# A change to a kernel

A Trainium2 kernel in Tile. Each change is traced through the code before it is run; then its result is given, and at the end why.

## The inputs

From the reference program:

~~~python
D_MODEL = 1024
BATCH = 1
SEQ = 256
DEPTH = 2
D_FF = 2816
CONV_K = 4
SSM_EXPAND = 2
SSM_INNER = SSM_EXPAND * D_MODEL
SSM_HEAD_DIM = 64
SSM_HEADS = SSM_INNER // SSM_HEAD_DIM
SSM_GROUPS = 4
SSM_STATE = 128
SSM_CONV_DIM = SSM_INNER + 2 * SSM_GROUPS * SSM_STATE
SSM_CHUNK = 128
DN_HEADS = 8
DN_HEAD_K = 128
DN_HEAD_V = 128
DN_K_DIM = DN_HEADS * DN_HEAD_K
DN_V_DIM = DN_HEADS * DN_HEAD_V
DN_CONV_DIM = 2 * DN_K_DIM + DN_V_DIM
DN_CHUNK = 64
IN_SPLIT_SIZES = (SSM_INNER, SSM_CONV_DIM, SSM_HEADS,
                  DN_CONV_DIM, DN_V_DIM, DN_HEADS, DN_HEADS,
                  D_MODEL, D_MODEL)
IN_DIM = sum(IN_SPLIT_SIZES)
EPS = 1e-6
kernel_name = "hybrid_ssd_gdn_macaron_trunk"
_drawn_inputs = setup_inputs
def setup_inputs(seed: int = 0) -> dict:
    key = jax.random.key(seed)
    k = jax.random.split(key, 23)
    f32 = jnp.float32
    def dense(kk, shape, fan_in):
        return jax.random.normal(kk, shape, f32) * fan_in ** -0.5
    def gain(kk, shape):
        return 1.0 + 0.02 * jax.random.normal(kk, shape, f32)
    def dt_bias(kk, shape):
        u = jax.random.uniform(kk, shape, f32)
        dt = jnp.exp(u * (math.log(0.1) - math.log(1e-3)) + math.log(1e-3))
        return dt + jnp.log(-jnp.expm1(-dt))
    def a_log(kk, shape):
        return jnp.log(jax.random.uniform(kk, shape, f32, 1.0, 16.0))
    L = DEPTH
    return {
        "x": jax.random.normal(k[0], (BATCH, SEQ, D_MODEL), f32),
        "ffn1_norm": gain(k[1], (L, D_MODEL)),
        "ffn1_w_in": dense(k[2], (L, D_MODEL, 2 * D_FF), D_MODEL),
        "ffn1_w_out": dense(k[3], (L, D_FF, D_MODEL), D_FF),
        "mix_norm": gain(k[4], (L, D_MODEL)),
        "w_in": dense(k[5], (L, D_MODEL, IN_DIM), D_MODEL),
        "ssm_conv_w": dense(k[6], (L, CONV_K, SSM_CONV_DIM), CONV_K),
        "ssm_conv_b": 0.02 * jax.random.normal(k[7], (L, SSM_CONV_DIM), f32),
        "ssm_dt_bias": dt_bias(k[8], (L, SSM_HEADS)),
        "ssm_a_log": a_log(k[9], (L, SSM_HEADS)),
        "ssm_d": 1.0 + 0.1 * jax.random.normal(k[10], (L, SSM_HEADS), f32),
        "ssm_norm": gain(k[11], (L, SSM_INNER)),
        "ssm_w_branch": dense(k[12], (L, SSM_INNER, D_MODEL), SSM_INNER),
        "dn_conv_w": dense(k[13], (L, CONV_K, DN_CONV_DIM), CONV_K),
        "dn_dt_bias": dt_bias(k[14], (L, DN_HEADS)),
        "dn_a_log": a_log(k[15], (L, DN_HEADS)),
        "dn_norm": gain(k[16], (L, DN_HEAD_V)),
        "dn_w_branch": dense(k[17], (L, DN_V_DIM, D_MODEL), DN_V_DIM),
        "w_out": dense(k[18], (L, D_MODEL, D_MODEL), D_MODEL),
        "ffn2_norm": gain(k[19], (L, D_MODEL)),
        "ffn2_w_in": dense(k[20], (L, D_MODEL, 2 * D_FF), D_MODEL),
        "ffn2_w_out": dense(k[21], (L, D_FF, D_MODEL), D_FF),
        "final_norm": gain(k[22], (D_MODEL,)),
    }
def setup_inputs(seed=0):
    import zlib
    import numpy as np
    out = dict(_drawn_inputs(seed))
    spreads = {}
    factors = {'ffn1_norm': 3.879,
     'ssm_conv_b': 2.948,
     'ssm_norm': 17.561,
     'dn_norm': 29.208,
     'ffn2_norm': 5.748,
     'final_norm': 7.957}
    for name, (base, spread) in spreads.items():
        noise = np.random.default_rng([zlib.crc32(name.encode()), seed]).standard_normal(out[name].shape)
        drawn = base * np.exp(spread * noise) if base else spread * noise
        out[name] = __import__('jax').numpy.asarray(drawn.astype(out[name].dtype))
    for name, factor in factors.items():
        out[name] = (out[name] * factor).astype(out[name].dtype)
    return out
~~~

## The kernel

This version passes the check below. Parts that the changes do not touch are left out, as marked.

~~~python
from contextlib import ExitStack
import concourse.bass as bass
import concourse.tile as tile
from concourse import mybir
from concourse._compat import with_exitstack
F32 = mybir.dt.float32
F32R = mybir.dt.float32r
I32 = mybir.dt.int32
AF = mybir.ActivationFunctionType
ALU = mybir.AluOpType
AX = mybir.AxisListType
PSUM = bass.MemoryType.PSUM
DRAM = bass.MemoryType.DRAM
P = 128
D = 1024
S = 256
DEPTH = 2
FF = 2816
EPS = 1e-6
KT = D // P
FC = FF // 256
GS = 4
LPW = 48 * 5 + 16 + 1
RPW = 112
CW = 7 * P
PRI = 400
NRAW = 5
NSPL = 5
START = 2
PLACES = 6 * [40]
TURN = (17, 19)
FFN = "f" + 8 * "c" + "A" + 4 * "c" + "A" + 4 * "c" + "A" + 2 * "c" + "A" + 2 * "c" + "BdBBBddddd"
PAIRS = [(1, 2), (3, 4), (5, 6), (7, 8)]
DIRECT = [0, 1, 18, 19, 20, 21]
ORDER = """
z20 s z10 z11 s z21 s M k1 k0 q1 k2 k3 K1 K0 q3 q0 K3 K2 v0 q2 I Q0 I Q3 I z30 v1 z31 Q2 v2 V0 I v3
V1 I V3 I Q1 V2 d0 R R R b3 R b2 b0 R b1 R d2 R x00 R d1 x01 R d3 R R P R g100 g101 D0 S0 x10 T0 D1
x11 g110 g111 S1 x20 T1 o x21 N D2 y S2 D3 x30 x31 T2 g000 g010 g001 S3 g011 T3
""".split()
@with_exitstack
def trunk_kernel(ctx, tc, x, wst, wsm, norms, lpar, rpar, cst, out):
    nc = tc.nc
    V, A, G, PE = nc.vector, nc.scalar, nc.gpsimd, nc.tensor
    cpool = ctx.enter_context(tc.tile_pool(name="cpool", bufs=1))
    wpool = ctx.enter_context(tc.tile_pool(name="wpool", bufs=1))
    slots = ctx.enter_context(tc.tile_pool(name="slots", bufs=1))
    s2 = ctx.enter_context(tc.tile_pool(name="s2", bufs=9))
    sm = ctx.enter_context(tc.tile_pool(name="sm", bufs=1))
    accp = ctx.enter_context(tc.tile_pool(name="accp", bufs=4, space=PSUM))
    trp = ctx.enter_context(tc.tile_pool(name="trp", bufs=4, space=PSUM))
    dram = ctx.enter_context(tc.tile_pool(name="dram", bufs=2, space=DRAM))
    def act(o, i, func=AF.Copy, **kw):
        return A.activation(out=o, in_=i, func=func, **kw)
    def tt(o, a, b, op):
        return V.tensor_tensor(out=o, in0=a, in1=b, op=op)
    def stt(o, a, s, b, op0, op1):
        return V.scalar_tensor_tensor(out=o, in0=a, scalar=s, in1=b, op0=op0, op1=op1)
    def ts(o, a, s1, op0, sc2=None, op1=None):
        if op1 is None:
            return V.tensor_scalar(out=o, in0=a, scalar1=s1, scalar2=None, op0=op0)
        return V.tensor_scalar(out=o, in0=a, scalar1=s1, scalar2=sc2, op0=op0, op1=op1)
    def f(ap):
        return ap.bitcast(F32)
    def tmp2(name):
        return s2.tile([P, 512], F32, tag="s2", name=name)
    def trb(name):
        return trp.tile([P, 512], F32, tag="tr", name=name)
    def accb(name):
        return accp.tile([P, 512], F32, tag="acc", name=name)
    def small(shape, name, bufs=2):
        return sm.tile(shape, F32, tag=name, name=name, bufs=bufs)
    n_dram = 2 * wst.shape[0]
    mix = (n_dram - 2 * DEPTH * (4 * FC + 22)) // DEPTH
    plan, stream = [], []
    def plan_plain(j, n):
        for i in range(j, j + n):
            stream.append(("w", i))
            plan.append(("d", [len(stream) - 1], len(stream)))
        return j + n
    def plan_ffn(j):
        o, j2, held = j + 4 * FC, j + 4 * FC + 22, []
        for kind in FFN:
            if kind in "fc":
                j = plan_plain(j, 4 if kind == "f" else 2)
            elif kind == "d":
                o = plan_plain(o, 1)
            elif kind == "A":
                y = len(stream)
                stream.extend([("y", o), ("w", o + 1), ("w", o + 2)])
                plan.append(("q0", (y, y, y + 1), y + 2))
                plan.append(("q1", (y, y + 1, y + 2), y + 3))
                plan.append(("q2", (y + 1, y, y + 2), y + 3))
                plan.append(("q3", (y, o + 3), y + 3))
                held.append((y, o + 2))
                o += 4
            else:
                y, b22 = held.pop(0)
                stream.append(("w", b22))
                plan.append(("q4", (len(stream) - 1,), len(stream)))
                stream.append(("w", b22 + 1))
                plan.append(("q5", (len(stream) - 1,), len(stream)))
                plan.append(("q6", (y,), len(stream)))
        return j2
    j0 = 0
    for _ in range(DEPTH):
        j0 = plan_ffn(plan_plain(plan_ffn(j0), mix))
    assert j0 == n_dram
    n_raw = len(stream)
    limit = []
    for _, _, need in plan:
        m, room = need, NRAW
        while m < n_raw:
            room -= stream[m][0] == "w"
            if not room:
                break
            m += 1
        limit.append(m)
    n_forms = len(plan)
    state = {"loaded": 0, "prepped": 0, "taken": 0, "last": None, "hold": False, "behind": {}, "late": {}, "first": 0, "turns": {}, "first_chunk": False, "cap": n_forms}
    raws, halves = {}, {}
    def tile_of(i):
        return wst[i // 2, :, (i % 2) * 1024 :][:, 0:1024]
    def add_to(r, i):
        G.dma_start(out=r[:], in_=tile_of(i), accum_op=ALU.add)
    def load(j):
        kind, i = stream[j][:2]
        if kind == "+":
            add_to(raws[stream[j][2]], i)
            return
        if kind == "y":
            r = slots.tile([P, 1024], F32, tag=f"y{state['first']}", name="wsum")
            state["first"] = (state["first"] + 1) % 4
        else:
            r = wpool.tile([P, 1024], F32, tag="wraw", name="wraw", bufs=NRAW)
        with ExitStack() as behind:
            if kind != "w":
                behind.enter_context(tc.issue_after(state["last"].ins))
            state["last"] = nc.sync.dma_start(r[:], tile_of(i))
        raws[j] = r
    def prep(i):
        kind, js, _ = plan[i]
        hi = wpool.tile([P, 1024], F32R, tag="whi", name="whi", bufs=NSPL)
        lo = wpool.tile([P, 1024], F32R, tag="wlo", name="wlo", bufs=NSPL)
        r = raws[js[0]]
        with ExitStack() as behind:
            for ins in state["behind"].pop(i, ()):
                behind.enter_context(tc.issue_after(ins))
            state["whi"] = act(hi[:], r[:])
            if kind in ("q1", "q2"):
                to, by = (raws[k][:] for k in js[1:])
                tt(to, to, by, ALU.add)
            if i in state["late"]:
                behind.enter_context(tc.issue_after(state["late"].pop(i).ins))
            tt(lo[:], r[:], f(hi[:]), ALU.subtract)
        if kind == "q0":
            tt(r[:], r[:], raws[js[2]][:], ALU.add)
        elif kind == "q3":
            add_to(r, js[1])
        for k in {"q0": (), "q1": (), "q2": js[::2], "q3": ()}.get(kind, (js[0],)):
            raws.pop(k)
        halves[i] = (hi, lo)
    def ahead(key, n, fn):
        while state[key] < n:
            fn(state[key])
            state[key] += 1
    def take():
        j = state["taken"]
        state["taken"] = j + 1
        ahead("loaded", limit[min(j + NSPL, n_forms) - 1], load)
        ahead("prepped", min(j + 1 if state["hold"] else j + NSPL, n_forms, state["cap"]), prep)
        return halves.pop(j)
    def rsqrt(o, v, shape):
        state["pow"] = G.tensor_tensor(out=o, in0=v, in1=mhalf[:, 0:1].to_broadcast(shape), op=ALU.pow)
    def norm_vec(i):
        nw = cpool.tile([P, D], F32, tag="nw", name="nw")
        with tc.issue_after(state["last"].ins):
            nc.sync.dma_start(nw[:], norms[i].partition_broadcast(P))
        return [nw[:, n * 512 : (n + 1) * 512] for n in range(2)]
    h = cpool.tile([P, 2, D], F32, name="h")
    cs = cpool.tile([P, CW], F32, name="cs")
    row = slots.tile([1, D], F32, tag="y0", name="row")
    nc.scalar.dma_start(row[:], norms[0:1, :])
    nc.scalar.dma_start(cs[:, 0:P], cst[:, 0:P])
    for t in range(2):
        for n in range(2):
            nc.sync.dma_start(
                h[:, t, n * 512 : (n + 1) * 512], x[t * P : (t + 1) * P, n * 512 : (n + 1) * 512]
            )
    ahead("loaded", 4, load)
    nc.sync.dma_start(cs[:, P:CW], cst[:, P:CW])
    ident = cs[:, 0:P]
    U = cs[:, P : 2 * P]
    UU = cs[:, P : 3 * P]
    LIMN = cs[:, 3 * P : 3 * P + 64]
    LIMT = cs[:, 3 * P + 64 : 4 * P]
    SEL = [cs[:, 4 * P : 5 * P], cs[:, 5 * P : 6 * P]]
    LAST = cs[:, 6 * P : 7 * P]
    mhalf = cpool.tile([P, 1], F32, name="mhalf")
    V.memset(mhalf[:], -0.5)
    one = cpool.tile([1, P], F32, name="one")
    V.memset(one[:], 1.0)
    nw0 = [trb("nw0")[:] for _ in range(2)]
    for n in range(2):
        PE.matmul(nw0[n], one[:], row[:, n * 512 : (n + 1) * 512], start=True, stop=True)
    Y = [cpool.tile([P, 512], F32, name=f"Y{i}") for i in range(2)]
    for y in Y:
        G.memset(y[:], 0.0)
    uW = cpool.tile([P, KT * 2 * S + 64], F32R, name="uW")
    uT = uTh = uTl = None
    places = list(PLACES)
    def place_input():
        nonlocal uT, uTh, uTl
        o = places.pop(0)
        uT = uW[:, o : o + KT * 2 * S].rearrange("p (k o t) -> p k o t", k=KT, o=2)
        uTh, uTl = uT[:, :, 0], uT[:, :, 1]
    def rstd_of(t):
        ss = small([P, 2], "ss")
        for n in range(2):
            junk = tmp2("junk")
            state["square"] = act(junk[:], h[:, t, n * 512 : (n + 1) * 512], AF.Square, scale=1.0 / 32.0, accum_out=ss[:, n : n + 1])
        z = small([P, 2], "zz")
        ts(z[:, 0:1], ss[:, 0:1], ss[:, 1:2], ALU.add, EPS, ALU.add)
        rsqrt(z[:, 1:2], z[:, 0:1], [P, 1])
        return z[:, 1:2]
# ... lines 225 to 231 left out
        def turn(n):
            bank = trb("hnT")
            for k in range(4):
                PE.transpose(bank[:, k * P : (k + 1) * P], hns[n][:, k * P : (k + 1) * P], ident)
            oh = uTh[:, 4 * n : 4 * n + 4, t * P : (t + 1) * P]
            ol = uTl[:, 4 * n : 4 * n + 4, t * P : (t + 1) * P]
            bv = bank[:].rearrange("p (k t) -> p k t", k=4)
            return [act(oh, bv), tt(ol, bv, f(oh), ALU.subtract)]
# ... lines 240 to 242 left out
        with tc.high_priority(offset=PRI):
# ... lines 244 to 279 left out
    def mm3(ps, lh, ll, rh, rl, start, stop):
        PE.matmul(ps, lh, rh, start=start, stop=False)
        PE.matmul(ps, lh, rl, start=False, stop=False)
        return PE.matmul(ps, ll, rh, start=False, stop=stop)
    def mm3w(ps, wh, wl, mh, ml, start, stop, cut=False):
        PE.matmul(ps, wh, mh, start=start, stop=False)
        if cut:
            PE.matmul(ps[:, :P], wh, ml[:, :P], start=False, stop=False)
            PE.matmul(ps[:, P:], wh, ml[:, P:], start=False, stop=False)
        else:
            PE.matmul(ps, wh, ml, start=False, stop=False)
        PE.matmul(ps, wl, mh, start=False, stop=stop)
# ... lines 292 to 317 left out
    def chan_chunk(ps, cut=False):
# ... lines 319 to 335 left out
    def out_chunks(ps, stat, ks, last, group=1, split=False, first=None):
# ... lines 337 to 360 left out
    def residual(po, nw):
        def add(t):
            banks = [(po[t][n][:], n * 512) for n in range(2)]
            if nw is None and t == 1:
                banks.append((po[2][:, 0:256], 768))
            for bank, c0 in banks:
                hv = h[:, t, c0 : c0 + bank.shape[-1]]
                ins = stt(hv, bank, 0.5, hv, ALU.mult, ALU.add)
            return ins
        if nw is None:
            return add
        norm_in(nw, add)
    def close(po, stat, n_k, nw):
        out_chunks(po, stat, list(range(2)), n_k - 1, group=2)
        out_chunks(po, stat, list(range(2, n_k - NSPL)), n_k - 1)
        state["hold"] = True
        out_chunks(po, stat, list(range(n_k - NSPL, n_k)), n_k - 1, group=NSPL, split=nw is None)
        return residual(po, nw)
    def block_products(todo, begin, end):
        for bank, st, prs in todo:
            wh, wl = take()
            for i, p in enumerate(prs):
                sh, sl = st(p)
                c = slice(i * 512, (i + 1) * 512)
                mm3(bank[:], sh, sl, wh[:, c], wl[:, c], begin and i == 0, end and i == 1)
# ... lines 386 to 388 left out
        def onto(o, u):
            G.dma_start(out=o, in_=u[:], accum_op=ALU.add)
# ... lines 391 to 401 left out
    def close_blocks(po, stat, sums, pb, nw):
        direct, joined, n = list(DIRECT), join(pb), 0
        rest = FFN[FFN.rindex("c") + 1 :]
        for kind in rest[: len(rest) - NSPL]:
# ... lines 406 to 419 left out
        if nw is None:
            po.append(trb("tail"))
        out_chunks(po, stat, direct, direct[-1], group=NSPL, split=nw is None, first=False)
        return residual(po, nw)
    def ffn(nxt):
        gh = [slots.tile([P, 8, S], F32R, tag=t_, name="gh") for t_ in ("sA", "sB", "sC")]
        gl = [slots.tile([P, 8, S], F32R, tag=t_, name="gl") for t_ in ("sD", "sE", "sF")]
        bsa = slots.tile([P, 2, 2, 3, P], F32R, tag="sG", name="bsa")
        bsb = slots.tile([P, 16, P], F32R, tag="sH", name="bsb")
        bsc = slots.tile([P, 4, 2, P], F32R, tag="sI", name="bsc")
        bsd = s2.tile([P, 2, 2, P], F32R, tag="s2", name="bsd")
        bsb3 = bsb[:, 0:12].rearrange("p (i o j) t -> p i o j t", i=2, o=2)
        bsb1 = bsb[:, 12:16].rearrange("p (i o) t -> p i o t", i=2)
        def sums(p, j):
            q, i = (p - 1) // 2, (p - 1) % 2
            if j < 3:
                b = (bsa[:], bsb3)[q % 2]
                return b[:, i, 0, j, :], b[:, i, 1, j, :]
            b = (bsc[:, 0:2], bsc[:, 2:4], bsb1, bsd[:])[q]
            return b[:, i, 0, :], b[:, i, 1, :]
# ... lines 440 to 455 left out
        def split(k0, bv):
            oh = gh[k0 // 8][:, k0 % 8 : k0 % 8 + 2, :]
            ol = gl[k0 // 8][:, k0 % 8 : k0 % 8 + 2, :]
            act(oh, bv)
            tt(ol, bv, f(oh), ALU.subtract)
        def stat(k, t):
            return (gh[k // 8][:, k % 8, t * P : (t + 1) * P], gl[k // 8][:, k % 8, t * P : (t + 1) * P])
        ps = [accb("f0"), accb("f1")]
# ... lines 464 to 471 left out
        for c in range(FC - 1):
            g2 = tmp2("g2")
            for a in range(2):
# ... lines 475 to 477 left out
                sg = s2.tile([P, S], F32, tag="ca", name="sg", bufs=2)
# ... lines 479 to 504 left out
    def mixer(l, nxt):
        with tc.issue_after(state["last"].ins):
            wsr = slots.tile([P, KT, 48], F32, tag="y3", name="wsr")
            nc.sync.dma_start(wsr[:], wsm[l])
            rp = cpool.tile([P, RPW], F32, tag="rp", name="rp")
            nc.sync.dma_start(rp[:], rpar[l].partition_broadcast(P))
            lp = cpool.tile([P, LPW], F32, tag="lp", name="lp")
# ... lines 512 to 519 left out
        def tok_unit(key, part, done):
            if part != 1:
                open_[key] = [accb("t0"), accb("t1")]
            tok_chunk(open_[key], range(KT) if part is None else range(4 * part, 4 * part + 4))
            if part != 0:
                for t in range(2):
                    done(t, open_[key][t])
        def z_unit(g, part):
            if part != 1:
                yz[g] = slots.tile([P, 2, 512], F32, tag=f"y{g}", name="yz")
            tok_unit(("z", g), part, lambda t, ps: act(yz[g][:, t, :], ps[:], AF.Silu))
        def conv(ps, ti, dest, bias):
            cp = lp[:, 5 * ti : 5 * ti + 5]
            ca = s2.tile([P, S], F32, tag="ca", name="ca", bufs=2)
            if bias:
                act(ca[:], ps, AF.Identity, scale=cp[:, 3:4], bias=cp[:, 4:5])
            else:
                act(ca[:], ps, AF.Copy, scale=cp[:, 3:4])
            for j in range(1, 4):
                stt(ca[:, j:], ps[:, : S - j], cp[:, 3 - j : 4 - j], ca[:, j:], ALU.mult, ALU.add)
            act(dest, ca[:].rearrange("p (c i) -> p c i", c=4), AF.Silu)
        z_unit(0, None)
        wsc = cpool.tile([P, KT, 2, 48], F32R, tag="wsc", name="wsc")
# ... lines 543 to 550 left out
        rows = sm.tile([40, 2, P], F32, tag="rows", name="rows", bufs=1)
        rdram = dram.tile([40, S], F32, tag="rdram", name="rdram")
        gbt = []
        def scalars():
# ... lines 555 to 562 left out
            smT = s2.tile([96, S], F32, tag="s2", name="smT")
# ... lines 564 to 572 left out
            scr = s2.tile([P, 5, 2, 40], F32, tag="s2", name="scr")
            xb, ax, z, s_, q_ = (scr[:, i] for i in range(5))
            tt(xb, pv[:, :, 0:40], rp[:, None, 0:40].to_broadcast([P, 2, 40]), ALU.add)
            act(dq[:, :, 8:16], pv[:, :, 40:48], AF.Tanh, scale=0.5)
# ... lines 577 to 579 left out
            with tc.issue_after(act(z, ax, AF.Exp, scale=-1.0).ins):
                act(ea[:], alog, AF.Exp)
            ts(s_, z, 2.0, ALU.add)
            V.reciprocal(out=s_, in_=s_)
            tt(s_, s_, z, ALU.mult)
            tt(q_, s_, s_, ALU.mult)
            ts(z, q_, 1.0 / 15.0, ALU.mult)
            for d_ in (13.0, 11.0, 9.0, 7.0, 5.0, 3.0):
                stt(z, z, 1.0 / d_, q_, ALU.add, ALU.mult)
            stt(z, z, 1.0, s_, ALU.add, ALU.mult)
            ts(ax, xb, 0.0, ALU.max)
            stt(sp[:], z, 2.0, ax, ALU.mult, ALU.add)
# ... lines 592 to 616 left out
        kP = slots.tile([P, 4, 4, 2, 64], F32, tag="sA", name="kP")
        qP = slots.tile([P, 4, 4, 2, 64], F32, tag="sB", name="qP")
        Q = slots.tile([P, 16, P], F32, tag="sC", name="Q")
        AT = slots.tile([P, 16, P], F32, tag="sD", name="AT")
        T = slots.tile([P, 16, P], F32, tag="sE", name="T")
        TT = slots.tile([P, 16, P], F32, tag="sF", name="TT")
# ... lines 623 to 625 left out
        dT = slots.tile([P, 16, 64], F32, tag="sI", name="dT")
        dN = slots.tile([P, 16, 64], F32, tag="y3", name="dN")
        kd = slots.tile([P, 3, 4, P], F32, tag="sG", name="kd")
        vb = slots.tile([P, 4, 4, P], F32, tag="sH", name="vb")
# ... lines 630 to 637 left out
        def masks():
            for hp in range(4):
                gb = s2.tile([P, 2, 4, 64], F32, tag="s2", name="gb")
# ... lines 641 to 667 left out
        def turned(src, hp):
            bank = trb("turned")
            for c in range(4):
                PE.transpose(bank[:, c * P : (c + 1) * P], src[:, hp, c].rearrange("p a i -> p (a i)"), ident)
            nb = small([P, 4], "nb")
            junk = tmp2("x2")
            for c in range(4):
                sl = slice(c * P, (c + 1) * P)
                act(junk[:, sl], bank[:, sl], AF.Square, accum_out=nb[:, c : c + 1])
            return bank, nb
        def own(bank, x, y, hp):
            for c in range(4):
                for a in range(2):
                    PE.matmul(
                        bank[64 * a : 64 * a + 64, c * 64 : (c + 1) * 64], x[:, hp, c, a, :], y[:, hp, c, a, :],
                        start=True, stop=True,
                    )
        qev = {}
        def k_unit(hp):
# ... lines 687 to 690 left out
            def rest():
# ... lines 692 to 699 left out
                kk = s2.tile([P, 4, 64], F32, tag="s2", name="kk")
# ... lines 701 to 716 left out
            def rest():
                _, nb = turned(qP, hp)
                ts(oe[:, hp], nb[:], EPS, ALU.add, EPS * 128.0, ALU.mult)
                qkb = trb("qkb")
                own(qkb, kP, qP, hp)
                for a in range(2):
                    rows_ = slice(64 * a, 64 * a + 64)
                    qk = qkb[rows_, 0:256].rearrange("p (c i) -> p c i", c=4)
                    tt(AT[rows_, 4 * hp : 4 * hp + 4, rows_], dT[rows_, 4 * hp : 4 * hp + 4], qk, ALU.mult)
                yield
            return rest()
        def v_unit(hp):
            ps = accb("vv")
            chan_chunk(ps, hp == 2)
            vP = s2.tile([P, 4, 2, 64], F32, tag="s2", name="vP")
            for a in range(2):
                conv(ps[:, a * S : (a + 1) * S], 16 + 2 * hp + a, vP[:, :, a, :], False)
            def rest():
                vtb = trb("vtb")
                for c in range(4):
                    PE.transpose(vtb[:, c * P : (c + 1) * P], vP[:, c].rearrange("p a i -> p (a i)"), ident)
                for c in range(4):
                    act(vb[:, c, hp, :], vtb[:, c * P : (c + 1) * P], scale=c2[:, hp, c : c + 1])
                yield
            return rest()
        def invert():
            dq1 = dram.tile([P, 16, 16], F32, tag="dq1", name="dq1")
            dq2 = dram.tile([P, 2, 16, 16], F32, tag="dq2", name="dq2")
# ... lines 745 to 747 left out
            X = s2.tile([P, 16, 16], F32, tag="s2", name="X")
            X2 = s2.tile([P, 2, 16, 16], F32, tag="s2", name="X2")
# ... lines 750 to 768 left out
            def half_mm(bank, i, lhsT, rhs, w=64):
                for r in (0, 64):
                    PE.matmul(bank[r : r + 64, i * w : (i + 1) * w], lhsT[:, r : r + 64], rhs, start=True, stop=True)
# ... lines 772 to 820 left out
        def recur():
            St = slots.tile([P, 2, 4, P], F32, tag="sI", name="St")
            for c in range(4):
                if c > 0:
                    ksb = trb("ksb")
                    qsb = trb("qsb")
                    for src, bank in ((kP, ksb), (qP, qsb)):
                        for hp in range(4):
                            for a in range(2):
                                PE.matmul(
                                    bank[64 * a : 64 * a + 64, hp * P : (hp + 1) * P],
                                    src[:, hp, c, a, :], St[:, a, hp, :], start=True, stop=True,
                                )
                    rh = tmp2("rh")
                    os_ = tmp2("os")
                    for hp in range(4):
                        stt(
                            rh[:, hp * P : (hp + 1) * P], ksb[:, hp * P : (hp + 1) * P], c3n[:, hp, c : c + 1],
                            vb[:, c, hp, :], ALU.mult, ALU.add,
                        )
                    for hp in range(4):
                        act(os_[:, hp * P : (hp + 1) * P], qsb[:, hp * P : (hp + 1) * P], scale=eG[:, hp, c : c + 1])
                    rv = rh[:]
                    yield
                else:
                    rv = vb[:, 0].rearrange("p h d -> p (h d)")
                vnb = trb("vnb")
                for hp in range(4):
                    PE.matmul(vnb[:, hp * P : (hp + 1) * P], TT[:, 4 * hp + c, :], rv[:, hp * P : (hp + 1) * P], start=True, stop=True)
                vn = tmp2("vn")
                act(vn[:], vnb[:])
                yield
                if c < 3:
                    sbk = [trb("sb0"), trb("sb1")]
                    for hp in range(4):
                        for a in range(2):
                            PE.matmul(
                                sbk[a][:, hp * P : (hp + 1) * P],
                                kd[64 * a : 64 * a + 64, c, hp, :], vn[64 * a : 64 * a + 64, hp * P : (hp + 1) * P],
                                start=True, stop=True,
                            )
                    for a in range(2):
                        if c == 0:
                            act(St[:, a].rearrange("p h d -> p (h d)"), sbk[a][:])
                        else:
                            for hp in range(4):
                                sv = sbk[a][:, hp * P : (hp + 1) * P]
                                stt(St[:, a, hp, :], St[:, a, hp, :], egl[:, 2 * hp + a, c : c + 1], sv, ALU.mult, ALU.add)
                ob = trb("ob")
                for hp in range(4):
                    PE.matmul(ob[:, hp * P : (hp + 1) * P], AT[:, 4 * hp + c, :], vn[:, hp * P : (hp + 1) * P], start=True, stop=True)
                ov = vb[:, c].rearrange("p h d -> p (h d)")
                if c > 0:
                    tt(ov, ob[:], os_[:], ALU.add)
                else:
                    act(ov, ob[:])
                o2 = tmp2("o2")
                act(o2[:], ov, AF.Square)
                so = small([P, 4], "so")
                V.tensor_reduce(out=so[:], in_=o2[:].rearrange("p (h d) -> p h d", h=4), axis=AX.X, op=ALU.add)
                stt(so[:], so[:], 1.0 / 128.0, oe[:, :, c], ALU.mult, ALU.add)
                rsqrt(so4[:, c], so[:], [P, 4])
                yield
                tt(vb[:, c], vb[:, c], so4[:, c, :, None].to_broadcast([P, 4, P]), ALU.mult)
        def drain(g):
            for _ in g:
                pass
        def zd_unit(hp):
            ps = accb("zd")
            chan_chunk(ps)
            act(late["zdT"][:, 2 * hp : 2 * hp + 2, :].rearrange("p h t -> p (h t)"), ps[:], AF.Silu)
        def bc_unit(i, dst):
            ps = accb("bc")
            chan_chunk(ps)
            for a in range(2):
                conv(ps[:, a * S : (a + 1) * S], 24 + 2 * i + a, dst[:, 2 * i + a].rearrange("p (c i) -> p c i", c=4), True)
        late = {}
        def bcm(i):
            if "BC" not in late:
                late["BC"] = slots.tile([P, 8, S], F32, tag="sC", name="BC")
            bc_unit(i, late["BC"])
        def zdm(i):
            if "zdT" not in late:
                late["zdT"] = slots.tile([P, 8, S], F32, tag="sE", name="zdT")
            zd_unit(i)
        def ssd_pre():
            BT, CT = late["BC"][:, 0:4], late["BC"][:, 4:8]
            cbt = slots.tile([P, 3 * GS, P], F32, tag="sF", name="cbt")
            late["cbx"] = cbx = cbt[:, 2 * GS :]
            late["cbm"] = cbm = cbt[:, : 2 * GS].rearrange("p (g t) l -> p g t l", g=GS)
            for g in range(GS):
                cbb = trb("cbb")
                PE.matmul(cbb[:, 0 : 2 * P], BT[:, g, 0:P], CT[:, g, :], start=True, stop=True)
                PE.matmul(cbb[:, 2 * P : 3 * P], BT[:, g, P : 2 * P], CT[:, g, P : 2 * P], start=True, stop=True)
                tt(
                    cbm[:, g],
                    cbb[:].rearrange("p (t o l) -> p t o l", t=2, o=2)[:, :, 0, :],
                    U[:, None, :].to_broadcast([P, 2, P]),
                    ALU.mult,
                )
                act(cbx[:, g], cbb[:, P : 2 * P])
            yield
        xsT = {}
        decs = {}
        def decay(g):
            dc = slots.tile([P, 8, 2, P], F32, tag=("sA", "sB")[g % 2], name="dc")
            nc.sync.dma_start(
                dc[:].rearrange("p h t l -> p (h t l)"),
                rdram[8 * g : 8 * g + 8].rearrange("a b -> (a b)").partition_broadcast(P),
            )
            tt(
                dc[:], dc[:],
                ac[:, :, 8 * g : 8 * g + 8].rearrange("p t h -> p h t")[:, :, :, None].to_broadcast([P, 8, 2, P]),
                ALU.subtract,
            )
            dv = dc[:].rearrange("p h t l -> p (h t l)")
            ts(dv, dv, 0.0, ALU.min)
            act(dv, dv, AF.Exp)
            tt(dc[:], dc[:], late["cbm"][:, g, None].to_broadcast([P, 8, 2, P]), ALU.mult)
            decs[g] = dc
        def xs_unit(g, i):
            if i == 0:
                xsT[g] = slots.tile([P, 4, S], F32, tag=("sG", "sI")[g % 2], name="xsT")
            ps = accb("xs")
            chan_chunk(ps, (g, i) == (2, 0))
            for a in range(2):
                conv(
                    ps[:, a * S : (a + 1) * S], 32 + 4 * g + 2 * i + a,
                    xsT[g][:, 2 * i + a].rearrange("p (c i) -> p c i", c=4), True,
                )
        def ssd(g):
            dc = decs[g]
            hs = slice(8 * g, 8 * g + 8)
            def bc8(ap):
                return ap[:, :, None].to_broadcast([P, 8, 64])
            def v8(ap):
                return ap.rearrange("p (h d) -> p h d", h=8)
            xd, xt = [], []
            for t in range(2):
                xb_ = trb("xsb")
                for k in range(4):
                    PE.transpose(xb_[:, k * P : (k + 1) * P], xsT[g][:, k, t * P : (t + 1) * P], ident)
                d1 = tmp2("xD")
                d2 = tmp2("xdt")
                tt(v8(d1[:]), v8(xb_[:]), bc8(dsk[:, hs]), ALU.mult)
                tt(v8(d2[:]), v8(xb_[:]), bc8(sp[:, t, hs]), ALU.mult)
                xd.append(d1)
                xt.append(d2)
            xe = tmp2("xe")
            tt(v8(xe[:]), v8(xt[0][:]), bc8(dE[:, hs]), ALU.mult)
            yield
            for t in range(2):
                yb = trb("ydb")
                for hh in range(8):
                    for r in (0, 64):
                        PE.matmul(
                            yb[r : r + 64, hh * 64 : (hh + 1) * 64], dc[:, hh, t, r : r + 64],
                            xt[t][:, hh * 64 : (hh + 1) * 64], start=True, stop=True,
                        )
                tt(xd[t][:], xd[t][:], yb[:], ALU.add)
            yob = trb("yob")
            PE.matmul(yob[:], late["cbx"][:, g, :], xe[:], start=True, stop=True)
            yo = tmp2("yo")
            tt(v8(yo[:]), v8(yob[:]), bc8(eA[:, hs]), ALU.mult)
            tt(xd[1][:], xd[1][:], yo[:], ALU.add)
            ss = small([P, 2], "sss")
            for t in range(2):
                yv = yz[g][:, t, :]
                tt(yv, yv, xd[t][:], ALU.mult)
                jk = tmp2("jk")
                act(jk[:], yv, AF.Square, accum_out=ss[:, t : t + 1])
            ts(ss[:], ss[:], 1.0 / 512.0, ALU.mult, EPS, ALU.add)
            rr = small([P, 2], "srr")
            rsqrt(rr[:], ss[:], [P, 2])
            for t in range(2):
                yv = yz[g][:, t, :]
                act(yv, yv, scale=rr[:, t : t + 1])
            yield
        tg = {}
        def gate(s_, n, part):
            if s_ not in tg:
                tg[s_] = slots.tile([P, 2, D], F32, tag=("sA", "sD")[s_], name="tg")
            v = tg[s_][:, :, n * 512 : (n + 1) * 512]
            tok_unit(("g", s_, n), part, lambda t, ps: act(v[:, t, :], ps[:], AF.Tanh, scale=0.5))
        brT = {}
        def dn_T(hp):
            bank = trb("oT")
            bv = bank[:].rearrange("p (a c i) -> p a c i", a=2, c=4)
            for c in range(4):
                PE.transpose(bv[:, :, c, :], vb[:, c, hp, :], ident)
            og = tmp2("og")
            stt(og[:], bank[:], dnw, late["zdT"][:, 2 * hp : 2 * hp + 2, :].rearrange("p h t -> p (h t)"), ALU.mult, ALU.mult)
            oh = s2.tile([P, 2, S], F32R, tag="s2", name="bh")
            ol = s2.tile([P, 2, S], F32R, tag="s2", name="bl")
            act(oh[:].rearrange("p a t -> p (a t)"), og[:])
            tt(ol[:].rearrange("p a t -> p (a t)"), og[:], f(oh[:]).rearrange("p a t -> p (a t)"), ALU.subtract)
            brT[("d", hp)] = (oh, ol)
        def ss_T(j):
            bank = trb("yT")
            g, k0 = j // 2, (j % 2) * 2
            for k in range(2):
                for t in range(2):
                    c0 = (k0 + k) * P
                    PE.transpose(bank[:, k * S + t * P : k * S + (t + 1) * P], yz[g][:, t, c0 : c0 + P], ident)
            oh = s2.tile([P, 2, S], F32R, tag="s2", name="bh")
            ol = s2.tile([P, 2, S], F32R, tag="s2", name="bl")
            for k in range(2):
                w = snw[:, 2 * j + k : 2 * j + k + 1]
                act(oh[:, k], bank[:, k * S : (k + 1) * S], scale=w)
                stt(ol[:, k], bank[:, k * S : (k + 1) * S], w, f(oh[:, k]), ALU.mult, ALU.subtract)
            brT[("s", j)] = (oh, ol)
        def branch(kind, n, mk, tail=1):
            ps = [[accb("b"), accb("b")] for _ in range(2)]
            held = {}
            def stat(k, t):
                oh, ol = held[k // 2]
                return oh[:, k % 2, t * P : (t + 1) * P], ol[:, k % 2, t * P : (t + 1) * P]
            made = 1
            for j0 in list(range(n - tail)) + [n - tail]:
                js = range(j0, j0 + (tail if j0 == n - tail else 1))
                while made < min(js[-1] + 2, n):
                    mk(made)
                    made += 1
                for j in js:
                    held[j] = brT.pop((kind, j))
                out_chunks(ps, stat, [2 * j + i for j in js for i in range(2)], 2 * n - 1, group=2 * len(js))
            return ps
        def dn_branch():
            ps = branch("d", 4, dn_T)
            m = tg[1]
            for t in range(2):
                for n in range(2):
                    sl = slice(n * 512, (n + 1) * 512)
                    stt(m[:, t, sl], m[:, t, sl], 1.0, ps[t][n][:], ALU.add, ALU.mult)
        sc, inv, rc = scalars(), invert(), recur()
        units = {"k": k_unit, "q": q_unit, "v": v_unit}
        rests, heads = {}, {}
        def step(name):
            kind, arg = name[0], name[1:]
            num = [int(c) for c in arg if c.isdigit()]
            if kind == "z":
                z_unit(num[0], num[1])
            elif kind in "kqv":
                rests[name] = units[kind](*num)
            elif kind in "KQV":
                drain(rests[name.lower()])
            elif kind == "s":
                next(sc, None)
            elif kind == "M":
                masks()
            elif kind == "I":
                next(inv, None)
            elif kind == "R":
                next(rc, None)
            elif kind == "b":
                bcm(*num)
            elif kind == "d":
                zdm(*num)
            elif kind == "x":
                xs_unit(*num)
            elif kind == "P":
                drain(ssd_pre())
            elif kind == "D":
                decay(*num)
            elif kind == "g":
                gate(*num)
            elif kind == "S":
                heads[num[0]] = ssd(*num)
                next(heads[num[0]])
            elif kind == "T":
                drain(heads[num[0]])
            elif kind == "o":
                dn_T(0)
            elif kind == "y":
                ss_T(0)
            elif kind == "N":
                dn_branch()
        for name in ORDER:
            step(name)
        m = tg[1]
        ps = branch("s", 8, ss_T)
        mh = slots.tile([P, KT, S], F32R, tag="sE", name="mh")
        ml = slots.tile([P, KT, S], F32R, tag="sH", name="ml")
        def merge(t):
            for n in range(2):
                sl = slice(n * 512, (n + 1) * 512)
                mt = tmp2("mt")
                stt(mt[:], tg[0][:, t, sl], 1.0, ps[t][n][:], ALU.add, ALU.mult)
                tt(m[:, t, sl], m[:, t, sl], mt[:], ALU.add)
                bank = trb("mT")
                for k in range(4):
                    PE.transpose(bank[:, k * P : (k + 1) * P], m[:, t, n * 512 + k * P : n * 512 + (k + 1) * P], ident)
                oh = mh[:, 4 * n : 4 * n + 4, t * P : (t + 1) * P]
                ol = ml[:, 4 * n : 4 * n + 4, t * P : (t + 1) * P]
                bv = bank[:].rearrange("p (k t) -> p k t", k=4)
                act(oh, bv)
                tt(ol, bv, f(oh), ALU.subtract)
        for t in range(2):
            with tc.high_priority(offset=PRI):
                merge(t)
        po = [[accb("o"), accb("o")] for _ in range(2)]
        def stat(k, t):
            return mh[:, k, t * P : (t + 1) * P], ml[:, k, t * P : (t + 1) * P]
        close(po, stat, 8, nxt)
    norm_first(nw0)
    for l in range(DEPTH):
        ffn(norm_vec(3 * l + 1))
        mixer(l, 3 * l + 2)
        add = ffn(norm_vec(3 * l + 3) if l + 1 < DEPTH else None)
    nw = norm_vec(3 * DEPTH)
    for t in range(2):
        add(t)
        cuts = ((0, 512), (512, 1024)) if t == 0 else ((0, 512), (512, 768), (768, 1024))
        ss = small([P, 4], "ssf", 1) if t else small([P, 2], "ss")
        o = tmp2("fo"), tmp2("fo")
        for i, (c0, c1) in enumerate(cuts):
            junk = tmp2("junk")
            act(junk[:, : c1 - c0], h[:, t, c0:c1], AF.Square, scale=1.0 / 32.0, accum_out=ss[:, i : i + 1])
            n = c0 // 512
            tt(o[n][:, c0 - 512 * n : c1 - 512 * n], h[:, t, c0:c1], nw[n][:, c0 - 512 * n : c1 - 512 * n], ALU.mult)
            if i == 1 and t:
                tt(ss[:, 3:4], ss[:, 0:1], ss[:, 1:2], ALU.add)
        z = small([P, 2], "zz")
        ts(z[:, 0:1], ss[:, i : i + 1], ss[:, 3:4] if t else ss[:, 0:1], ALU.add, EPS, ALU.add)
        rsqrt(z[:, 1:2], z[:, 0:1], [P, 1])
        ts(o[0][:], o[0][:], z[:, 1:2], ALU.mult)
        act(o[1][:], o[1][:], scale=z[:, 1:2])
        nc.sync.dma_start(out[t * P : (t + 1) * P, 0:512], o[0][:])
        (nc.scalar if t else nc.sync).dma_start(out[t * P : (t + 1) * P, 512:1024], o[1][:])
def _layout(inp):
    import numpy as np
    f32 = np.float32
    def cols(w):
        n = w.shape[1] // 512
        a = w.reshape(2, 4, P, n, 512)
        return a.transpose(3, 0, 2, 1, 4).reshape(2 * n, P, 2048)
    def chans(w):
        n = w.shape[1] // 256
        return w.reshape(8, P, n, 256).transpose(2, 1, 0, 3).reshape(n, P, 2048)
    def rows(w):
        n = w.shape[0] // 256
        return w.reshape(n, 2, P, 1024).transpose(0, 2, 1, 3).reshape(n, P, 2048)
    def blocks(w):
        a = w.reshape(2 * FC, P, 2, 512)
        out, direct, prs = [], list(DIRECT), list(PAIRS)
        for kind in FFN:
            if kind == "d":
                out.append(a[direct.pop(0)].reshape(P, 1024))
            elif kind == "A":
                two = prs.pop(0)
                for r, c in ((0, 0), (0, 1), (1, 1), (1, 0)):
                    out.append(np.concatenate([a[2 * p + r, :, c] for p in two], axis=1))
        return np.stack(out).reshape(FC, 2, P, 1024).transpose(0, 2, 1, 3).reshape(FC, P, 2048)
    wst, wsm, lpar, rpar, norms = [], [], [], [], []
    for l in range(DEPTH):
        def ffn(wi, wo):
            gate, up = wi[:, :FF], wi[:, FF:]
            wst.append(cols(np.concatenate([gate[:, :256], up[:, :256]], axis=1)))
            both = np.stack([gate[:, 256:].reshape(D, -1, P), up[:, 256:].reshape(D, -1, P)], axis=2)
            wst.append(chans(both.reshape(D, -1)))
            wst.append(blocks(wo))
        ffn(inp["ffn1_w_in"][l], inp["ffn1_w_out"][l])
        w = inp["w_in"][l]
        o = 0
        parts = []
        for s in (2048, 3072, 32, 3072, 1024, 8, 8, 1024, 1024):
            parts.append(w[:, o : o + s])
            o += s
        z_s, xbc, dt_s, qkv, z_d, b_d, a_d, g_s, g_d = parts
        zs, kc, qc, vc = cols(z_s), chans(qkv[:, 1024:2048]), chans(qkv[:, :1024]), chans(qkv[:, 2048:])
        xc, zd, gs, gd = chans(xbc[:, :2048]), chans(z_d), cols(g_s), cols(g_d)
        pieces = {"N": rows(inp["dn_w_branch"][l])}
        pieces.update({f"z{g}{i}": zs[2 * g + i : 2 * g + i + 1] for g in range(GS) for i in range(2)})
        for key, w, n in (("k", kc, 4), ("q", qc, 4), ("v", vc, 4), ("d", zd, 4), ("b", chans(xbc[:, 2048:]), 4)):
            pieces.update({f"{key}{i}": w[i : i + 1] for i in range(n)})
        pieces.update({f"x{g}{i}": xc[2 * g + i : 2 * g + i + 1] for g in range(GS) for i in range(2)})
        for s, w in enumerate((gs, gd)):
            pieces.update({f"g{s}{n}{i}": w[2 * n + i : 2 * n + i + 1] for n in range(2) for i in range(2)})
        wst += [zs[:2]] + [pieces[name] for name in ORDER if name in pieces]
        wst.append(rows(inp["ssm_w_branch"][l]))
        wst.append(rows(inp["w_out"][l]))
        ffn(inp["ffn2_w_in"][l], inp["ffn2_w_out"][l])
        wsm.append(np.concatenate([dt_s, a_d, b_d], axis=1).reshape(KT, P, 48).transpose(1, 0, 2))
        cw = np.zeros((48, P, 5), f32)
        dc = inp["dn_conv_w"][l]
        sc = inp["ssm_conv_w"][l]
        sb = inp["ssm_conv_b"][l]
        order = [(dc, 1024, 8, None), (dc, 0, 8, None), (dc, 2048, 8, None), (sc, 2048, 8, sb), (sc, 0, 16, sb)]
        i = 0
        for cwt, c0, n, bias in order:
            for j in range(n):
                sl = slice(c0 + j * P, c0 + (j + 1) * P)
                cw[i, :, :4] = cwt[:, sl].T
                if bias is not None:
                    cw[i, :, 4] = bias[sl]
                i += 1
        lpar.append(
            np.concatenate(
                [cw.transpose(1, 0, 2).reshape(P, 240), inp["ssm_norm"][l].reshape(16, P).T, inp["dn_norm"][l].reshape(P, 1)],
                axis=1,
            )
        )
        rpar.append(
            np.concatenate(
                [inp["ssm_dt_bias"][l], inp["dn_dt_bias"][l], inp["ssm_a_log"][l], inp["dn_a_log"][l], inp["ssm_d"][l]]
            )
        )
        norms += [inp["ffn1_norm"][l], inp["mix_norm"][l], inp["ffn2_norm"][l]]
    norms.append(inp["final_norm"])
    i = np.arange(P)
    U = (i[:, None] <= i[None, :]).astype(f32)
    same = (i[:, None] // 64 == i[None, :] // 64).astype(f32)
    big = f32(1e30)
    i64, j64 = i[:64][None, :], i[:, None] % 64
    limn = np.where(i64 < j64, f32(0), big).astype(f32)
    limt = np.where(j64 <= i64, f32(0), -big).astype(f32)
    last = np.repeat((i == P - 1).astype(f32)[:, None], P, axis=1)
    sel = [((i[:, None] // 64 == c) & (i[:, None] % 64 == i[None, :] % 64)).astype(f32) for c in range(2)]
    cst = np.concatenate([np.eye(P, dtype=f32), U, U * same, limn, limt] + sel + [last], axis=1)
    return {
        "x": inp["x"].reshape(S, D),
        "wst": np.concatenate(wst, axis=0),
        "wsm": np.stack(wsm),
        "norms": np.stack(norms),
        "lpar": np.stack(lpar),
        "rpar": np.stack(rpar),
        "cst": cst.astype(f32),
    }
def kernel(**inputs):
    import numpy as np
    import concourse.bacc as bacc
    from concourse.bass_utils import run_bass_kernel_spmd
    laid = _layout({k: np.asarray(v) for k, v in inputs.items()})
    nc = bacc.Bacc("TRN2", target_bir_lowering=False, num_devices=1)
    arrays, args = {}, []
    for name in ("x", "wst", "wsm", "norms", "lpar", "rpar", "cst"):
        a = np.ascontiguousarray(laid[name])
        arrays[f"in_{name}_dram"] = a
        args.append(nc.dram_tensor(f"in_{name}_dram", a.shape, mybir.dt.from_np(a.dtype), kind="ExternalInput").ap())
    args.append(nc.dram_tensor("out_dram", (S, D), F32, kind="ExternalOutput").ap())
    with tile.TileContext(nc) as tc:
        trunk_kernel(tc, *args)
    r = run_bass_kernel_spmd(nc, [arrays], core_ids=[0])
    return r.results[0]["out_dram"].reshape(1, S, D)
~~~

## The check

Each version is built for the chip and then run in the instruction-level simulator with its race detector on. The run must end, and the outputs must be finite and agree with the reference within bounds. A version can fail by a data race, a semaphore race, a deadlock, NaN or inf, wrong values, a read of memory that it has not written, or a refusal by the build. The simulator fills memory that was never written with NaN and refuses most reads of bytes that still belong to an earlier tile. Tile gives a tile its slot at its first write; tiles of one tag take their slots in the order in which the code first writes them, while other ready work may be reordered; a deadlock over slots is found when the kernel is built. The race detector takes semaphore waits and drains, with what follows from them, as order. Queue order serves between TensorE's matmuls and transposes, except in the row-tile case below; on another engine it does not order a compute instruction's write after an earlier compute instruction's read, whatever the distance. It also counts as data races, when nothing orders them, two engines on one PSUM bank and 32-partition quadrant, reads included; two matmuls from different row tiles of one tiling mode into one bank and quadrant; and two Pool instructions in which different Q7 cores both read or both write the same 16 partitions, the cores being counted from each operand's start partition. A wait on an engine's compute instruction covers its earlier compute instructions. Most reads of SBUF or PSUM bytes last written under another tensor's name are refused, padding included.

## Change 1, to the kernel above

~~~diff
--- before.py
+++ after.py
@@ -34,8 +34,8 @@
 DIRECT = [0, 1, 18, 19, 20, 21]
 ORDER = """
 z20 s z10 z11 s z21 s M k1 k0 q1 k2 k3 K1 K0 q3 q0 K3 K2 v0 q2 I Q0 I Q3 I z30 v1 z31 Q2 v2 V0 I v3
-V1 I V3 I Q1 V2 d0 R R R b3 R b2 b0 R b1 R d2 R x00 R d1 x01 R d3 R R P R g100 g101 D0 S0 x10 T0 D1
-x11 g110 g111 S1 x20 T1 o x21 N D2 y S2 D3 x30 x31 T2 g000 g010 g001 S3 g011 T3
+V1 I V3 I Q1 V2 d0 R R R b3 R b2 b0 R b1 R d2 R x00 R d1 x01 R d3 R R P R g100 D0 g101 S0 x10 T0 D1
+g000 x11 g110 S1 x20 g111 T1 D2 o g010 x21 N y S2 x30 D3 g001 T2 x31 g011
 """.split()
 @with_exitstack
 def trunk_kernel(ctx, tc, x, wst, wsm, norms, lpar, rpar, cst, out):
@@ -999,7 +999,7 @@
         tg = {}
         def gate(s_, n, part):
             if s_ not in tg:
-                tg[s_] = slots.tile([P, 2, D], F32, tag=("sA", "sD")[s_], name="tg")
+                tg[s_] = slots.tile([P, 2, D], F32, tag=("sC", "sD")[s_], name="tg")
             v = tg[s_][:, :, n * 512 : (n + 1) * 512]
             tok_unit(("g", s_, n), part, lambda t, ps: act(v[:, t, :], ps[:], AF.Tanh, scale=0.5))
         brT = {}
@@ -1029,7 +1029,7 @@
                 act(oh[:, k], bank[:, k * S : (k + 1) * S], scale=w)
                 stt(ol[:, k], bank[:, k * S : (k + 1) * S], w, f(oh[:, k]), ALU.mult, ALU.subtract)
             brT[("s", j)] = (oh, ol)
-        def branch(kind, n, mk, tail=1):
+        def branch(kind, n, mk, tail=1, between={}):
             ps = [[accb("b"), accb("b")] for _ in range(2)]
             held = {}
             def stat(k, t):
@@ -1038,6 +1038,8 @@
             made = 1
             for j0 in list(range(n - tail)) + [n - tail]:
                 js = range(j0, j0 + (tail if j0 == n - tail else 1))
+                if j0 in between:
+                    step(between[j0])
                 while made < min(js[-1] + 2, n):
                     mk(made)
                     made += 1
@@ -1098,7 +1100,7 @@
         for name in ORDER:
             step(name)
         m = tg[1]
-        ps = branch("s", 8, ss_T)
+        ps = branch("s", 8, ss_T, between={1: "S3", 3: "T3"})
         mh = slots.tile([P, KT, S], F32R, tag="sE", name="mh")
         ml = slots.tile([P, KT, S], F32R, tag="sH", name="ml")
         def merge(t):
~~~

### Trace

1. Hunks in order.
   - `ORDER` tail: g000 and g010 move forward among the x units, D0 goes between g100 and g101, x20 goes between g110 and g111, and N sits between g010 and g001. S3 and T3 leave the list. Touched: weight order, tag "acc", slots tags.
   - `gate`: tg[0] moves from tag "sA" to "sC".
   - `branch` signature: a `between` dictionary, read only.
   - `branch` loop: `step(between[j0])` before `mk`.
   - Final call: S3 at j0=1, T3 at j0=3. Touched: "tr" banks, s2 slots, yz[3].

2. Weight order. Does the host layout follow? `_layout` uses `[pieces[name] for name in ORDER if name in pieces]`, and `step` walks the same list. The new tail still names x10 to x31, all eight g pieces and N once each. S and T take no weights. Each `take()` therefore still meets its own piece, and the totals in `mix` are unchanged.

3. Tag "sC". Who holds it before tg[0]? In the mixer, Q, then BC in `bcm`. BC's last reads are in `ssd_pre` (step P): `BT`, `CT` matmuls. tg[0]'s first write is the `act(v[:, t, :], ps[:], AF.Tanh, scale=0.5)` at g001, long after P. tg[0] is next read in `merge`. The tag has one slot, and its earlier owners finish without tg[0], so this closes. Tag "sA" is left to decay's D0 and D2.

4. S3 and T3 inside `branch`. Does ss_T read yz[3] before T3 writes it? ss_T(6) is the first with g=3. At j0=1, `made` reaches 3; at j0=3, T3 is traced first and then `made` reaches 5. ss_T(6) comes at j0=5. The order is right, and D3 has made `decs[3]` while x30 and x31 have filled xsT[3].

5. PSUM tag "acc": `accp` has bufs=4, and `accb` uses the one tag for all callers. `tok_unit` runs `if part != 1: open_[key] = [accb("t0"), accb("t1")]`, and the reader `done` runs only `if part != 0`. A g piece with last digit 0 thus opens two banks, and they are held until its twin with digit 1.
   - g100, D0, g101: two banks opened, then closed. D0 uses no bank.
   - x10: one bank, released after conv.
   - g000: opens two (call them A, B), held until g001.
   - x11: one bank, released.
   - g110: takes C and D. All four are now held.

6. x20 comes next, before g111, and `ps = accb("xs")` needs a fifth bank. Does it stop for good? g111 opens no bank. By the layout a piece is 2048 columns, hence two 1024-column halves, so x20 and g111 together use four of the five whi/wlo slots. g111 can be scheduled ahead of blocked x20 and frees C and D. This place can resolve.

7. g010 and after. Once g111 and x20 have finished, g010 opens two more banks. g000 is still open, since g001 is far later. Held: A, B (g000) and C, D (g010). Then x21 asks `accb("xs")`: none is free. N follows with `ps = [[accb("b"), accb("b")] for _ in range(2)]`, four more banks, and x30 wants one. Only after them come g001 and g011, which release the first four.

8. Can g001 pass ahead as g111 could? g001 needs its own weight halves. The order of takes after g010 is x21: 2, N: dn_w_branch has 1024 rows, `rows` gives 4 pieces, so 8 halves; x30: 2; then g001. Its first half is the thirteenth. `whi` and `wlo` have `bufs=NSPL`, which is 5, and tiles of one tag are first written in code order.
   - Slots 1 and 2 hold x21's halves, unread because x21 has no bank.
   - Slots 3 to 5 hold N's first three halves; N's banks come after x21's in tag "acc", so these stay unread too.
   - The sixth half (N's fourth) has no slot, and g001's can never be written.
   The cycle is: x21 waits for g000's or g010's banks; those wait for g001 or g011; these wait for weight slots; those wait for x21 and N.

9. Does an unprinted line break the cycle? The inside of `tok_chunk` and `chan_chunk` is left out, but the bank requests, the part split and the slot counts are printed. In the old order, g000, g010, g001 had no bank request from another unit between them, and N preceded g000, so no such cycle existed.

10. The remaining `branch` for "s" would also want four banks, but by then g011 would have closed everything. Nothing new there.

11. Weighing: layout, tag "sC" and the moved S3/T3 close. The bank and weight-slot cycle at x21 holds on every schedule and is found while building, before any value exists. The forecast is a deadlock over slots.

Verdict before the run: it deadlocks (chance of passing: 4 in 100).

### Result

The version deadlocked.

~~~text
DeadlockException: Deadlock detected!
Tile xs_5579 (needed by I-5592, InstMatmult from kernel.py::285) is waiting for a slot of tag 'acc' of pool 'accp' (bufs=4); all of that tag's slots are held by t0_5189, t0_5541, t1_5190, t1_5542.
Tile whi_5588 (needed by I-5590, InstActivation from kernel.py::53) is waiting for a slot of tag 'whi' (without tag= or offset=, a tile's tag is its name) of pool 'wpool' (bufs=5); all of that tag's slots are held by whi_5435, whi_5441, whi_5545, whi_5551, whi_5582.
Tile wraw_5667 (needed by I-5668, InstDMACopy from kernel.py::138) is waiting for a slot of tag 'wraw' (without tag= or offset=, a tile's tag is its name) of pool 'wpool' (bufs=5); all of that tag's slots are held by wraw_5439, wraw_5543, wraw_5549, wraw_5580, wraw_5586.
Tile bl_5843 (needed by I-5845, InstTensorScalarPtr from kernel.py::57) is waiting for a slot of tag 's2' of pool 's2' (bufs=9); all of that tag's slots are held by bh_5537, bh_5663, bh_5710, bh_5757, bh_5842, bl_5538, bl_5664, bl_5711, bl_5758.
If the tiles on a line above must be live at the same time, raise bufs= for their tag or give some of them another tag.
  line 1263, in kernel: with tile.TileContext(nc) as tc:
~~~

## Trying a fix

Steps 7 and 8 found it: xs_5579 is x21's bank; t0_5189/t1_5190 belong to g000, t0_5541/t1_5542 to g010. whi_5435 and whi_5441 are x21's halves, whi_5545, whi_5551, whi_5582 N's first three, whi_5588 its fourth. Both gate pairs must avoid spanning N.

~~~diff
--- before.py
+++ after.py
@@ -36,5 +36,5 @@
 z20 s z10 z11 s z21 s M k1 k0 q1 k2 k3 K1 K0 q3 q0 K3 K2 v0 q2 I Q0 I Q3 I z30 v1 z31 Q2 v2 V0 I v3
 V1 I V3 I Q1 V2 d0 R R R b3 R b2 b0 R b1 R d2 R x00 R d1 x01 R d3 R R P R g100 D0 g101 S0 x10 T0 D1
-g000 x11 g110 S1 x20 g111 T1 D2 o g010 x21 N y S2 x30 D3 g001 T2 x31 g011
+g000 x11 g001 g110 S1 x20 g111 T1 D2 o x21 N y S2 x30 g010 D3 T2 x31 g011
 """.split()
 @with_exitstack
~~~

At most three "acc" banks are held among the gates and x units, and none stays open at N or at the last branch. The host layout follows ORDER. g001 now writes tg[0] in "sC" earlier, still after BC's reads in P. The hidden risk is S3 in the branch: its five "s2" tiles plus two bh/bl pairs make nine, exactly the slots, and T3 also peaks at nine. The count closes, so passing is likely. Chance of passing: 85 in 100.

The patched version passed the check.

The run confirms that closing g000 before g110 opens, and opening g010 only after N, cures the deadlock; the patched version was not run on a chip. It gives up g000's span over x20 and g010's place before N. Placing g001 right after g000 looks open too. By the reasoning of step 6, g000 needs only to close ahead of N, so closing it before g110 opens is earlier than this cycle asks, and the run does not test the two moves apart. The "s2" counts take the left-out body of `out_chunks` to write no "s2" tile. The forecast's "T3 also peaks at nine" is false: seven "s2" tiles are live on entry, and `xt` and `xe` are last read before `yo` is written.

## Why change 1 failed

The rule comes from the code: a gate opened with last digit 0 keeps two of the four "acc" banks until its twin with digit 1 runs `done`, and the twin's weight halves get slots only after those of every unit ahead of it. N alone needs all four banks and brings eight halves against five slots, so no gate may stay open across it. Before the change N stood ahead of g000, and no unit but g010 asked for an "acc" bank between g000 and g011.

On a chip. The build stops while the instructions are being ordered, so no program exists and nothing reaches a chip.

The trace in hindsight. Steps 5 to 8 decided it, with step 8 closing the cycle. By step 6, x20 gets through by way of g111, and the stall indeed came later, at x21. Step 9 set the left-out `tok_chunk` and `chan_chunk` aside, and the result bears that out. Step 1 named the s2 slots for S3 and T3 but no step counted them; the patched version keeps that `between` placement and the "sC" tag, so both hold in the simulator.

To carry over. When a reorder moves a unit that keeps accumulator banks between two calls, list the banks open at each later request, and then check whether the closing call's weight halves can get slots past the blocked units, given that tiles of one tag are first written in code order.
